# A change to a kernel

A Trainium2 kernel in raw Bass. Each change is traced through the code before it is run; then its result is given, and at the end why.

## The inputs

From the reference program:

~~~python
D_MODEL = 1024
BATCH = 1
SEQ = 512
DEPTH = 2
N_EVEN = (DEPTH + 1) // 2
N_ODD = DEPTH // 2
HEAD_DIM = 64
D_CONV_A = D_MODEL // 2
N_FOX_HEADS = (D_MODEL // 2) // HEAD_DIM
D_FOX = N_FOX_HEADS * HEAD_DIM
SHORT_CONV_WIDTH = 3
CONFORMER_CONV_WIDTH = 31
BLOCK_Q = 128
_FF_RAW = -(-8 * D_MODEL // 3)
D_FF = -(-_FF_RAW // 256) * 256
RMS_EPS = 1e-6
LN_EPS = 1e-5
OFF_GB = 0
OFF_GC = OFF_GB + D_CONV_A
OFF_XA = OFF_GC + D_CONV_A
OFF_Q = OFF_XA + D_CONV_A
OFF_K = OFF_Q + D_FOX
OFF_V = OFF_K + D_FOX
OFF_F = OFF_V + D_FOX
D_IN_EVEN = OFF_F + N_FOX_HEADS
N_A_LAYERS = DEPTH // 2
N_B_LAYERS = DEPTH - N_A_LAYERS
HG_EXPAND = 128
HG_HEADS = D_MODEL // HG_EXPAND
HG_DV = D_MODEL // HG_HEADS
HG_CHUNK = 32
ATT_HEAD_DIM = 64
ATT_Q_HEADS = D_MODEL // ATT_HEAD_DIM
ATT_KV_HEADS = 2
ATT_GROUP = ATT_Q_HEADS // ATT_KV_HEADS
WINDOW = 128
D_FF_2 = 2816
CONV_WIDTH = 3
EPS = 1e-6
F32 = jnp.float32
_drawn_inputs = setup_inputs
def setup_inputs(seed=0):
    out = dict(first_inputs(seed))
    for name, value in second_inputs(seed + 1).items():
        if name != "x":
            out[name + "_2"] = value
    return out
def setup_inputs(seed=0):
    import zlib
    import numpy as np
    out = dict(_drawn_inputs(seed))
    spreads = {}
    factors = {'b_pw1': 4.04,
     'ln_b': 4.315,
     'hg_norm_2': 6.962,
     'hg_lb_logits_2': 8.0,
     'hg_out_norm_2': 8.0,
     'kv_norm_2': 8.0,
     'attn_norm_2': 8.0,
     'attn_sinks_2': 8.0,
     'ffn_norm_2': 5.213,
     'ffn_conv_b_2': 8.0,
     'final_norm_2': 2.837}
    for name, (base, spread) in spreads.items():
        noise = np.random.default_rng([zlib.crc32(name.encode()), seed]).standard_normal(out[name].shape)
        drawn = base * np.exp(spread * noise) if base else spread * noise
        out[name] = __import__('jax').numpy.asarray(drawn.astype(out[name].dtype))
    for name, factor in factors.items():
        out[name] = (out[name] * factor).astype(out[name].dtype)
    return out
~~~

## The kernel

This version passes the check below. Parts that the changes do not touch are left out, as marked.

~~~python
from contextlib import ExitStack
import concourse.bass as bass
from concourse import mybir
F32 = mybir.dt.float32
F32R = mybir.dt.float32r
U32 = mybir.dt.uint32
ALU = mybir.AluOpType
ACT = mybir.ActivationFunctionType
AX_X = mybir.AxisListType.X
P = 128
T = 512
D = 1024
KC = D // P
# ... lines 14 to 20 left out
SHORT_TAPS, LONG_TAPS, FFN_TAPS = 3, 31, 3
RMS_EPS, LN_EPS = 1e-6, 1e-5
LOW_ROW = 32
NEVER = -1e30
LEVELS = (1, 2, 4, 8, 16, 32, 64)
FINE = 6
# ... lines 27 to 40 stand in the diff
HT = T // 2
PAIRS = KC // 2
SLOT_PARTS = (
    ("a_q", 4), ("a_k", 4), ("a_v", 4), ("a_conv", 12), ("a_out", 8), ("a_ffn_in", 2 * FC), ("a_ffn_out", FC),
    ("b_in", 16), ("b_out", 8), ("b_ffn_in", 2 * FC), ("b_ffn_out", FC),
# ... lines 46 to 48 left out
def starts(parts):
    at, out = 0, {}
    for name, n in parts:
        out[name] = at
        at += n
    return out, at
SLOT, N_SLOTS = starts(SLOT_PARTS)
VEC_PARTS = (
    ("mix_pre", 16), ("mix_post", 16), ("ffn_pre", 16), ("ffn_post", 16),
    ("w_forget", KC * FOX_HEADS), ("b_forget", 1), ("short_conv", SHORT_TAPS * 4),
    ("b_pw1", 16), ("w_dw", LONG_TAPS * KC), ("b_dw", KC), ("ln_g", KC), ("ln_b", KC), ("b_pw2", KC),
# ... lines 60 to 63 left out
VEC, N_VEC = starts(VEC_PARTS)
# ... lines 65 to 68 left out
SQ, _ = starts([(s, KC) for s in ORDER])
LATE = ("a_post", "a_fpost", "b_post", "b_fpost", "final")
POSTS = LATE[:4]
ACC, _ = starts([(s, KC - 2 if s == "final" else 3 + 2 * 4 if s in POSTS else KC - 1) for s in STATS])
SUM, _ = starts([(s, 2 if s in POSTS else 1) for s in STATS])
USED, _ = starts([(s, KC) for s in DIRECT])
RS, _ = starts([(s, HG_HEADS if s == "c_head" else 2 if s in POSTS else 1) for s in ORDER])
SPLITS = ("a_pre", "a_gate", "a_fpre", "b_pre", "b_ln", "b_fpre", "c_pre", "c_out", "c_fpre", "d_kv", "d_q", "d_fpre")
HALVED = ("a_fpre", "b_pre", "b_fpre", "c_pre")
SPLIT, _ = starts([(s, 4 if s == "a_gate" else 2 * KC if s in HALVED else KC) for s in SPLITS])
VALUE, _ = starts([("a_gate", 4), ("b_ln", KC), ("c_out", KC)])
TOK, _ = starts([(s, 1) for s in ("a_pre", "c_pre")])
RESID, _ = starts([(s, KC) for s in ("a_mix", "a_ffn", "b_mix", "b_ffn", "c_mix", "c_ffn", "d_mix", "d_ffn")])
MADE_IN = ("a_mix", "a_ffn", "b_mix", "b_ffn")
NORMED, _ = starts([(s, KC) for s in MADE_IN])
MADE, _ = starts([(s, KC + 4) for s in MADE_IN])
OUT_HALF, _ = starts([(s, 3 if "ffn" in s else 2) for s in MADE_IN])
FULL, _ = starts([(s, 3 if s in "ab" else 6) for s in "abcd"])
HID, _ = starts([(s, FC) for s in "abcd"])
CONVG, _ = starts([(s, 2 * FC) for s in "cd"])
BOUNDARY = {
    "a_post": ("a_mix", "mix_post", 0, "a_fpre"), "a_fpost": ("a_ffn", "ffn_post", 0, "b_pre"),
    "b_post": ("b_mix", "mix_post", KC, "b_fpre"), "b_fpost": ("b_ffn", "ffn_post", KC, "c_pre"),
}
# ... lines 93 to 102 stand in the diff
            return where.enter_context(nc.sbuf_tensor(name, shape, dt))
        def sem(name):
            return ctx.enter_context(nc.semaphore(name))
        h = sb("h", [P, KC, T], F32)
# ... lines 107 to 115 left out
        ut = sb("ut", [P, 2, T], F32)
# ... lines 117 to 120 left out
        ident = identity[:, :]
# ... lines 122 to 143 left out
        with ExitStack() as conf:
            by = sb("by", [P, KC, T], F32, conf)
            bshift = sb("bshift", [P, T], F32, conf)
            bsum = sb("bsum", [P, T], F32, conf)
            bmean = sb("bmean", [P, T], F32, conf)
# ... lines 149 to 159 stand in the diff
            with ExitStack() as qk:
                cq = sb("cq", [P, HG_HEADS, T], F32, qk)
                ck = sb("ck", [P, HG_HEADS, T], F32, qk)
            ccat_hi = sb("ccat_hi", [P, KC, T], F32R, hgrn)
# ... lines 164 to 186 left out
        banks = ctx.enter_context(nc.psum_tensor("bank", [P, 8, T], F32))
        bank = [banks[:, i, :] for i in range(8)]
        STAT, TOK_STAT = bank[4], bank[5]
        agc, ay, ac = sq[:, 0, :], sq[:, 1, :], acc[0:FOX_HEADS, :]
        raw_landed = [sem(f"raw_landed{j}") for j in range(RING)]
        hi_ready, w_ready, slot_done = sem("hi_ready"), sem("w_ready"), sem("slot_done")
        x_landed = [sem(f"x_landed{c}") for c in range(KC)]
        gain_landed, vec_landed, consts_landed, mask_landed, dist_landed = (sem(n) for n in (
            "gain_landed", "vec_landed", "consts_landed", "mask_landed", "dist_landed"))
        acc_ready, sum_full, scaled_ready, t2_ready = sem("acc_ready"), sem("sum_full"), sem("scaled_ready"), sem("t2_ready")
        wf_ready = sem("wf_ready")
        consts_made = sem("consts_made")
        sq_ready, sq_used, rs_ln, rs_ready = sem("sq_ready"), sem("sq_used"), sem("rs_ln"), sem("rs_ready")
        ut_ready, uh_ready, u_ready = sem("ut_ready"), sem("uh_ready"), sem("u_ready")
        made_ready, out_half, normed, h_ready, gain_ready = (sem(n) for n in (
            "made_ready", "out_half", "normed", "h_ready", "gain_ready"))
        out_full = sem("out_full")
        gate_ready, ht_ready, hh_ready, hid_ready = sem("gate_ready"), sem("ht_ready"), sem("hh_ready"), sem("hid_ready")
        gconv0_ready, gconv_ready = sem("gconv0_ready"), sem("gconv_ready")
        scaled_out, y_ready, yp_ready, y_stored = (sem(n) for n in ("scaled_out", "y_ready", "yp_ready", "y_stored"))
        a_evac, f_full, f_read, f_exp, f_ln, logf, c_ready = (sem(n) for n in (
            "a_evac", "f_full", "f_read", "f_exp", "f_ln", "logf", "c_ready"))
        gc_evac, gc_ready, z_ready, sconv = sem("gc_evac"), sem("gc_ready"), sem("z_ready"), sem("sconv")
        qk_evac, qkh_ready, qkl_ready, f_evac, c_high, c_low, zeroed, rounded = (sem(n) for n in ("qk_evac", "qkh_ready", "qkl_ready", "f_evac", "c_high", "c_low", "zeroed", "rounded"))
        tok_full, tok_ln, tok_ready = sem("tok_full"), sem("tok_ln"), sem("tok_ready")
        scores_ready, max_ready, exp_ready, inv_ready, p_ready = (sem(n) for n in (
            "scores_ready", "max_ready", "exp_ready", "inv_ready", "p_ready"))
        pt_full, pt_ready, o_ready, oh_ready, ol_ready = (sem(n) for n in (
# ... lines 215 to 220 stand in the diff
            sem(n) for n in ("shift_full", "shift_ready", "b_sums", "b_squares", "mean_full", "mean_ready", "msq_ready",
                             "var_full", "var_ready", "xc_ready", "yn_ready"))
        lb_step, c_evac, c_sig, c_qkf, i_evac, g_evac, g_ready = (sem(n) for n in (
            "lb_step", "c_evac", "c_sig", "c_qkf", "i_evac", "g_evac", "g_ready"))
        level_full, level_kept, coarse_kept, upd, pv_part, far_full, far_kept, co_full, co_evac, cg_mul = (sem(n) for n in (
            "level_full", "level_kept", "coarse_kept", "upd", "pv_part", "far_full", "far_kept", "co_full", "co_evac", "cg_mul"))
        d_kv_evac, d_vt_full, d_kv_ready, dk_low, d_q_evac, dq_high, dq_low = (sem(n) for n in (
            "d_kv_evac", "d_vt_full", "d_kv_ready", "dk_low", "d_q_evac", "dq_high", "dq_low"))
        ds_full, ds_ready, ds_max, ds_m, ds_nm, ds_exp, ds_sink, ds_den, ds_p = (sem(n) for n in (
            "ds_full", "ds_ready", "ds_max", "ds_m", "ds_nm", "ds_exp", "ds_sink", "ds_den", "ds_p"))
        dpt_full, dpt_ready, do_ready, doh_ready, dol_ready = (sem(n) for n in (
            "dpt_full", "dpt_ready", "do_ready", "doh_ready", "dol_ready"))
        def col(name, i=0, n=1):
# ... lines 234 to 239 stand in the diff
            return bank[(0 if "f" in stat else 4) + 2 * half + pair]
        def stat_bank(stat, half):
            return bank[(4 if "f" in stat else 3) + half]
        def rows_of(e):
            return slice(64 * e, 64 * e + 64)
        def halves_of(tile):
            return ((rows_of(0), tile[:, ::3, :]), (rows_of(1), tile[:, 1:3, :]))
        def window_small(c):
            at = 32 * (c % 2)
            return tuple(small[:, at + 8 * i:at + 8 * i + 8] for i in range(4))
        def pre_gain(split, c):
            name, at = {"a_pre": ("mix_pre", 0), "b_pre": ("mix_pre", KC), "c_pre": ("hg_norm", 0), "d_kv": ("kv_norm", 0),
                        "d_q": ("attn_norm", 0), "a_fpre": ("ffn_pre", 0), "b_fpre": ("ffn_pre", KC),
                        "c_fpre": ("ffn_norm_2", 0), "d_fpre": ("ffn_norm_2", KC)}[split]
            return col(name, at + c)
        wf = vec[:, VEC["w_forget"]:VEC["w_forget"] + KC * FOX_HEADS].rearrange("p (k n) -> p k n", k=KC)\
            .unsqueeze(2).to_broadcast([P, KC, P // FOX_HEADS, FOX_HEADS])
        select_raw = ap[:, 2:4, :].rearrange("p a (b n) -> p (a b) n", n=P)
        B_ITEMS = conformer_order()
        def after(eng, s, n):
            if not (isinstance(n, int) and n <= 0):
                eng.wait_ge(s, n)
        def ffn_full(eng, l, n):
            half, c = n // 4, n % 4
            if c < 3:
                eng.wait_ge(out_full, FULL[l] + 3 * half + c + 1)
# ... lines 266 to 272 stand in the diff
            def load(s, j, n):
                sp.dma_start(raw[:, j, :], weights[n]).then_inc(raw_landed[j], 16)
            def load_x(c):
                sp.dma_start(h[:, c, :], x_t[:, c, :]).then_inc(x_landed[c], 16)
            sp.dma_start(vec[:, 0:KC], vectors[:, 0:KC]).then_inc(gain_landed, 16)
# ... lines 278 to 283 left out
            sp.dma_start(vec[:, KC:], vectors[:, KC:]).then_inc(vec_landed, 16)
            load(3, 3, 3)
            sp.dma_start(identity[:, :], squares[:, 0:P]).then_inc(consts_landed, 16)
            sp.dma_start(ap[:, 0, 0:P], squares[:, P:2 * P]).then_inc(consts_landed, 16)
            sp.dma_start(select_raw, select_d).then_inc(consts_landed, 16)
            def loads(a, b):
                with sp.Fori(a // RING, b // RING) as i:
                    for j in range(RING):
                        sp.wait_ge(slot_done, RING * (i - 1) + j + 1)
                        sp.dma_start(raw[:, j, :], weights[bass.ds(RING * i + j, 1)].rearrange("o p n -> p (o n)"))\
                          .then_inc(raw_landed[j], 16)
            def load_next(s):
                sp.wait_ge(slot_done, s - RING + 1)
                load(s, s % RING, s)
# ... lines 298 to 321 stand in the diff
                load_next(s)
            load_taps()
            for c in range(KC):
                for s in (first + RING + 2 * c, first + RING + 2 * c + 1):
                    load_next(s)
                shift_gated(c)
            last = first + RING + 2 * KC
# ... lines 329 to 333 left out
            for c in range(KC):
                if c in POOL_LAST:
                    sp.wait_ge(yp_ready, POOL_LAST.index(c) + 1)
                else:
                    sp.wait_ge(y_ready, DVE_LAST.index(c) + 1)
                sp.dma_start(out_t[:, c, :], m[:, c, :]).then_inc(y_stored, 16)
# ... lines 340 to 358 stand in the diff
                pool.tensor_tensor(m[:, c, :], m[:, c, :], rs[:, :], ALU.mult).then_inc(yp_ready, 1)
        @block.tensor
        def _(pe):
# ... lines 362 to 367 left out
            def chunk(s, i, out, xh, xl, ready=None, ks=range(KC)):
# ... lines 369 to 375 left out
                if ks[-1] == KC - 1:
                    last.then_inc(slot_done, 1)
            def two_chunks(s, outs, xh, xl, ready, ready_hi=None):
                pe.wait_ge(w_ready, s + 2)
                for k in range(KC):
# ... lines 381 to 390 left out
                    for e in range(2):
# ... lines 392 to 394 left out
                        if k == KC - 1:
                            last.then_inc(slot_done, 1)
            def token_major(s, banks, first, final, free=None):
                j = s % RING
                pe.wait_ge(w_ready, s + 1)
                for t in range(TT):
                    if free:
                        free(t)
                    for k in range(2):
                        xs = slice(t * P, (t + 1) * P)
                        kk = 2 * first + k
# ... lines 406 to 408 left out
                last.then_inc(slot_done, 1)
# ... lines 410 to 437 left out
            def post_sums(stat, half):
                to = stat_bank(stat, half)[:, tokens(half)]
# ... lines 440 to 477 left out
            def feed_forward(l):
                s0, s1 = SLOT[f"{l}_ffn_in"], SLOT[f"{l}_ffn_out"]
# ... lines 480 to 513 left out
                def back_halved(n, halves, between=None):
# ... lines 515 to 517 left out
                    for c in range(4):
                        if between and c == 1:
                            between()
                        for kk in range(2):
                            ws = [w[:, j, 512 * kk + P * c:512 * kk + P * (c + 1)] for w in (w_hi, w_lo)]
                            for half in halves:
                                out = half_bank(f"{l}_fpost", half, c // 2)[:, tokens(c % 2)]
                                xh, xl = (x[:, 2 * n + kk, tokens(half)] for x in (hid_hi, hid_lo))
                                first, final = n == 0 and kk == 0 and c % 2 == 0, n == HALF - 1 and kk == 1
# ... lines 527 to 568 left out
            def scores(hd):
                e, c = hd % 2, hd // 2
                for qb in range(TT):
# ... lines 572 to 577 left out
                    pe.matmul(s[:, 0:w], select[:, hd:hd + 1].to_broadcast([P, P]), ac2[:, 0:w], start=False, stop=False)
                    pe.matmul(s[:, qb * P:w], ident_r[:, :], causal[:, :], start=False, stop=True).then_inc(scores_ready, 1)
            def attend(hd, between):
                pe.wait_ge(p_ready, 4 * hd + 4)
                for kt in range(TT):
                    for qb in range(kt, TT):
                        last = pe.transpose(bank[4 + kt][:, qb * P:(qb + 1) * P], ap[:, qb, kt * P:(kt + 1) * P], ident)
# ... lines 585 to 588 left out
                for kt in range(TT):
                    pe.wait_ge(pt_ready, 4 * hd + kt + 1)
                    for half, qbs in FOX_HALVES[kt]:
                        q = slice(qbs[0], qbs[-1] + 1, max(qbs[-1] - qbs[0], 1))
                        o = bank[3][rows_of(half), :].rearrange("p (b n) -> p b n", n=P)[:, q, :]
                        of = apt[:, kt, :].rearrange("p (b n) -> p b n", n=P)[:, q, :]
                        last = pe.matmul(o, av[:, kt, hd * FOX_DIM:(hd + 1) * FOX_DIM], of, start=(kt == 0), stop=(kt == qbs[-1]))
                        if kt == qbs[-1]:
                            last.then_inc(o_ready, 1)
            def conv_slot(n, ks=range(KC)):
# ... lines 599 to 601 left out
                elif n < 3:
                    pe.wait_ge(a_evac, TT)
                elif kind == 0:
                    pe.wait_ge(gc_evac, c)
                elif kind == 1:
# ... lines 607 to 623 left out
                    pe.wait_ge(ol_ready, 4 * (k - 3))
            pe.wait_ge(z_ready, 4)
            halved_out("a_post", "a_out", acat_hi, acat_lo, fox_ready)
            feed_forward("a")
# ... lines 628 to 655 stand in the diff
            pe.wait_ge(b_squares, KC - 2)
            pe.matmul(bank[7][:, :], ones[:, :], acc[:, :], start=True, stop=False)
            pe.wait_ge(xc_ready, KC)
            pe.matmul(STAT[:, :], ones[:, :], by[:, KC - 1, :], start=False, stop=True).then_inc(mean_full, 1)
# ... lines 660 to 667 left out
            def value_slot(n):
                def free(t):
                    if n == 0:
                        pe.wait_ge(c_evac, 2 * KC)
                    elif n == 4:
# ... lines 673 to 693 left out
            for g in range(2):
                for lv in range(N_LEVEL):
# ... lines 696 to 698 left out
                    for e in range(4):
# ... lines 700 to 710 left out
                        for t in range(TT):
# ... lines 712 to 717 left out
                            for at in range(0, P, step):
                                queries = cq[:, hd, t * P + at:t * P + at + step]\
                                    .rearrange("p (b two s) -> p b two s", two=2, s=mm)[:, :, 1, :]
                                to = slice((t * P + at) // 2, (t * P + at + step) // 2)
# ... lines 722 to 807 left out
            def window_values(c):
# ... lines 809 to 812 left out
                for n in range(TT):
                    pe.wait_ge(dpt_ready, 4 * c + n + 1)
                    first = 0 if n else 1
# ... lines 816 to 856 left out
        def _(act):
# ... lines 858 to 908 left out
            def keep(stat, n, src, t):
                _, gain, at, _ = BOUNDARY[stat]
                bias = shifted_gain[:, n:n + 1] if stat == "b_post" else 0.0
# ... lines 912 to 971 left out
            def feed_forward(l, second):
                s0, s1 = SLOT[f"{l}_ffn_in"], SLOT[f"{l}_ffn_out"]
# ... lines 974 to 1030 left out
            act.activation(ac2[:, :], ones[:, 0:1].to_broadcast([P, T]), ACT.Copy, scale=0.0).then_inc(zeroed, 1)
            first_slots(0, "a_pre")
            for n in range(8):
# ... lines 1034 to 1036 left out
                for e in range(2):
                    if n < 4:
                        act.activation(aq[rows_of(e), n, e, :], ut[rows_of(e), n % 2, :], ACT.Copy).then_inc(qkh_ready, 1)
                    else:
                        for to in range(2):
                            act.activation(ak_hi[rows_of(to), n - 4, e, :], ut[rows_of(e), n % 2, :], ACT.Copy).then_inc(qkh_ready, 1)
            act.wait_ge(f_read, 1)
            f8 = slice(0, FOX_HEADS)
# ... lines 1045 to 1048 left out
            act.activation(ap[f8, 1, :], ap[f8, 1, :], ACT.Ln, bias=1.0).then_inc(f_ln, 1)
# ... lines 1050 to 1052 left out
            act.activation(ac2[0:FOX_HEADS, :], ac[:, :], ACT.Copy).then_inc(c_high, 1)
            for n in range(1, 4):
                slot_over(SLOT["a_v"] + n)
            for t in range(TT):
                if t == 0:
                    act.wait_ge(tok_ready, TOK["a_pre"] + 1)
                act.activation(av[:, t, :], bank[t][:, :], ACT.Copy, scale=rs_tok[:, t:t + 1]).then_inc(a_evac, 1)
            nmax, rsum = small[:, 0:8], small[:, 8:16]
            for hd in range(FOX_HEADS):
                for qb in range(TT):
                    w, i = (qb + 1) * P, 4 * (hd % 2) + qb
                    act.wait_ge(max_ready, 4 * hd + qb + 1)
                    after(act, pt_full, 4 * hd)
                    act.activation(ap[:, qb, 0:w], bank[4 + qb][:, 0:w], ACT.Exp, bias=nmax[:, i:i + 1],
# ... lines 1067 to 1074 left out
                for kt in range(TT):
                    act.wait_ge(pt_full, 4 * hd + kt + 1)
                    after(act, o_ready, 2 * hd)
                    act.activation(apt[:, kt, kt * P:T], bank[4 + kt][:, kt * P:T], ACT.Copy).then_inc(pt_ready, 1)
                conv_over(slots[-1])
                act.wait_ge(o_ready, 2 * hd + 2)
                to = acat_hi[rows_of(hd % 2), 4 + hd // 2, :].rearrange("p (b n) -> p b n", n=P)
                found = bank[3][:, :].rearrange("p (b n) -> p b n", n=P)
                for (_, dst), (r, src) in zip(halves_of(to), halves_of(found)):
                    act.activation(dst, src[r], ACT.Copy).then_inc(oh_ready, 1)
# ... lines 1085 to 1088 left out
            def square_made(c):
                act.wait_ge(xc_ready, c + 1)
                if c >= 2:
                    act.wait_ge(b_squares, max(c - 2, 1))
                act.activation(sq[:, c % 2, :], by[:, c, :], ACT.Square).then_inc(sq_ready, 1)
# ... lines 1094 to 1113 stand in the diff
            act.activation(bmean[:, :], STAT[:, :], ACT.Copy, scale=1.0 / D).then_inc(mean_ready, 1)
            act.wait_ge(var_ready, 1)
            root("b_var", src=bvar, scale=1.0, e=1)
            act.preload_act_table_set("silu_and_others")
            for c in range(KC):
# ... lines 1119 to 1121 left out
                for dst, done in ((by_hi[:, c, :], uh_ready), (ut[:, v % 2, :], ut_ready)):
                    act.activation(dst, by[:, c, :], ACT.Silu, bias=col("ln_b", c), scale=col("ln_g", c)).then_inc(done, 1)
# ... lines 1124 to 1132 left out
            for n in range(16):
# ... lines 1134 to 1137 left out
                if n % 2:
                    act.activation(cq[:, c, :], ut[:, c % 2, :], ACT.Sigmoid).then_inc(c_sig, 1)
# ... lines 1140 to 1142 left out
            def value_over(n):
                if n % 4 < 3:
                    slot_over(SLOT["c_i"] + n)
                else:
                    half = slice(512 * (n // 4), 512 * (n // 4) + 512)
                    act.wait_ge(slot_done, SLOT["c_i"] + n + 1)
                    for t in range(TT):
                        act.activation(cv[:, t, half], bank[t][:, :], ACT.Copy, scale=rs_tok[:, t:t + 1]).then_inc(i_evac, 1)
# ... lines 1151 to 1155 left out
            def head_norm(hd):
# ... lines 1157 to 1161 left out
                root("c_head", hd, src, 1.0 / P, to=rs_head)
                high_of("c_out", hd, ccat_hi[:, hd, :])
            def keep_coarse(g, lv):
                mm = LEVELS[lv - 1]
                for e in range(0, 4, 2):
                    act.wait_ge(level_full, 4 * (8 * g + lv) + e + 2)
                    for at in range(0, P, 2 * mm):
                        kept = ca[at:at + mm, e:e + 2, :].rearrange("p e (t q) -> p e t q", q=P)[:, :, :, at + mm:at + 2 * mm]
                        found = banks[at:at + mm, 4 + e:6 + e, 0:T // 2]\
                            .rearrange("p e (t q) -> p e t q", q=P // 2)[:, :, :, at // 2:at // 2 + mm]
                        ins = act.activation(kept, found, ACT.Copy)
                    ins.then_inc(coarse_kept, 1)
# ... lines 1174 to 1278 left out
        def _(dve):
# ... lines 1280 to 1383 left out
            def feed_forward(l, second):
                s0 = SLOT[f"{l}_ffn_in"]
                def at(t, j, i):
# ... lines 1387 to 1491 left out
            dve.scalar_tensor_tensor(out=ap[f8, 2, :], in0=ap[f8, 0, :], scalar=0.0, in1=ap[f8, 1, :],
                                     op0=ALU.min, op1=ALU.subtract).then_inc(logf, 1)
            dve.memset(ap[f8, 3, :], 1.0).then_inc(logf, 1)
            dve.wait_ge(logf, 2)
            dve.tensor_tensor_scan(ac[:, :], ap[f8, 3, :], ap[f8, 2, :], 0.0, ALU.mult, ALU.add).then_inc(c_ready, 1)
# ... lines 1497 to 1499 left out
            dve.tensor_tensor(ac2[LOW_ROW:LOW_ROW + FOX_HEADS, :], ac[:, :], ac2[f8, :].bitcast(F32), ALU.subtract).then_inc(c_low, 1)
# ... lines 1501 to 1503 left out
            for hd in range(FOX_HEADS):
                o4 = 4 * (hd % 2)
                for qb in range(TT):
                    dve.wait_ge(scores_ready, 4 * hd + qb + 1)
                    dve.tensor_reduce(nmax[:, o4 + qb:o4 + qb + 1], bank[4 + qb][:, 0:(qb + 1) * P], AX_X, ALU.max,
# ... lines 1509 to 1516 left out
                for n in range(hd * 12 // 8, (hd + 1) * 12 // 8):
                    c, kind = n // 3, n % 3
                    dve.wait_ge(slot_done, SLOT["a_conv"] + n + 1)
                    if kind == 0:
                        after(dve, z_ready, c)
# ... lines 1522 to 1524 left out
                    if kind == 1:
                        dve.wait_ge(gc_ready, c + 1)
                        after(dve, sconv, 4 * c)
                        dve.tensor_tensor(az[:, SHORT_TAPS - 1:], agc[:, :], bank[1][:, :], ALU.mult).then_inc(z_ready, 1)
                        dve.wait_ge(z_ready, c + 1)
                        after(dve, ut_ready, VALUE["a_gate"] + c if c else 0)
                        for i, tap in enumerate((2, 1, 0)):
                            w = col("short_conv", tap * 4 + c)
                            if i == 0:
                                ins = dve.tensor_scalar(ay[:, :], az[:, tap:tap + T], w, None, ALU.mult)
                            else:
                                dve.wait_ge(sconv, 4 * c + i)
                                ins = dve.scalar_tensor_tensor(out=ay[:, :], in0=az[:, tap:tap + T], scalar=w,
                                                               in1=ay[:, :], op0=ALU.mult, op1=ALU.add)
                            ins.then_inc(sconv, 1)
# ... lines 1540 to 1549 left out
                for i, ((_, h_), (_, l_), (r, src)) in enumerate(zip(halves_of(hi), halves_of(lo), halves_of(found))):
                    dve.wait_ge(oh_ready, 2 * hd + i + 1)
                    dve.tensor_tensor(l_, src[r], h_.bitcast(F32), ALU.subtract).then_inc(ol_ready, 1)
            halved_out("a_post", "a_out")
# ... lines 1554 to 1561 stand in the diff
                    dve.wait_ge(b_sums, c - 1)
                first = by[:, 0, :] if c == 1 else bsum[:, :]
                dve.tensor_tensor(bsum[:, :], first, by[:, c, :], ALU.add).then_inc(b_sums, 1)
            def squares_of(c):
                dve.wait_ge(sq_ready, SQ["b_var"] + c + 1)
                if c > 1:
                    dve.wait_ge(b_squares, c - 1)
                dve.tensor_tensor(acc[:, :], sq[:, 0, :] if c == 1 else acc[:, :], sq[:, c % 2, :], ALU.add).then_inc(b_squares, 1)
            def shifted(c):
                if c == 0:
# ... lines 1572 to 1580 stand in the diff
                    after(dve, bz_ready, n // 2 - 1)
# ... lines 1582 to 1598 stand in the diff
                    dve.wait_ge(xc_ready, n)
                    if n >= 2:
                        sums(n - 1)
                    if n >= 3:
# ... lines 1603 to 1606 left out
            dve.scalar_tensor_tensor(out=bvar[:, :], in0=bank[7][:, :], scalar=1.0 / D, in1=bshift[:, :],
                                     op0=ALU.mult, op1=ALU.subtract).then_inc(var_ready, 1)
            dve.wait_ge(mean_ready, 1)
            def centred(c):
                dve.wait_ge(xc_ready, c + 1)
                dve.tensor_tensor(by[:, c, :], by[:, c, :], bmean[:, :], ALU.subtract).then_inc(xc_ready, 1)
# ... lines 1613 to 1615 left out
            for c in range(KC + 2):
                if c < KC:
                    dve.wait_ge(xc_ready, KC + c + 1)
                    dve.tensor_tensor(by[:, c, :], by[:, c, :], rs[:, :], ALU.mult).then_inc(yn_ready, 1)
# ... lines 1620 to 1626 left out
            l0, l1, e0, e1 = col("lb_logits", 0, KC), col("lb_logits", KC, KC), small[:, 16:24], small[:, 24:32]
# ... lines 1628 to 1630 left out
            dve.tensor_tensor(e0, l0, top, ALU.subtract).then_inc(lb_step, 1)
            dve.tensor_tensor(e1, l1, top, ALU.subtract).then_inc(lb_step, 1)
            dve.wait_ge(lb_step, 4)
            dve.tensor_tensor(top, e0, e1, ALU.add).then_inc(lb_step, 1)
# ... lines 1635 to 1639 left out
            dve.tensor_scalar(rest, lb, -1.0, 1.0, ALU.mult, ALU.add).then_inc(lb_step, 1)
            dve.wait_ge(lb_step, 8)
            dve.wait_ge(rs_ready, RS["c_pre"] + 1)
            for n in range(17):
                if n < 16:
                    c = n // 2
                    dve.wait_ge(slot_done, SLOT["c_fq"] + n + 1)
                    if n % 2 and c >= 2:
                        dve.wait_ge(c_qkf, 3 * (c - 1))
                    dve.tensor_tensor(ut[:, c % 2, :] if n % 2 else cf[:, c, :], bank[n % 4][:, :], rs[:, :], ALU.mult)\
# ... lines 1650 to 1859 left out
    before = 0 if lv <= 1 else 2 + 6 * (lv - 2)
    return per_group * g + before + (pair + 1 if lv == 1 else 3 * pair + 2)
def kernel(**inputs):
# ... lines 1863 to 1895 left out
    vectors = np.concatenate([
# ... lines 1897 to 1905 left out
    squares = np.concatenate([np.eye(P), np.where(colm <= row, 0.0, NEVER),
# ... lines 1907 to 1918 left out
    for name, v in arrays.items():
        arrays[name] = v = np.ascontiguousarray(v)
        args.append(nc.dram_tensor(f"{name}_dram", v.shape, mybir.dt.from_np(v.dtype), kind="ExternalInput").ap())
    args.append(nc.dram_tensor("out_dram", (P, KC, T), F32, kind="ExternalOutput").ap())
# ... lines 1923 to 1926 left out
~~~

## The check

Each version is built for the chip and then run in the instruction-level simulator with its race detector on. The run must end, and the outputs must be finite and agree with the reference within bounds. A version can fail by a data race, a semaphore race, a deadlock, NaN or inf, wrong values, a read of memory that it has not written, or a refusal by the build. The simulator fills memory that was never written with NaN and refuses most reads of bytes that still belong to an earlier tile. The race detector takes semaphore waits and drains, with what follows from them, as order. Queue order serves between TensorE's matmuls and transposes, except in the row-tile case below; on another engine it does not order a compute instruction's write after an earlier compute instruction's read, whatever the distance. It also counts as data races, when nothing orders them, two engines on one PSUM bank and 32-partition quadrant, reads included; two matmuls from different row tiles of one tiling mode into one bank and quadrant; and two Pool instructions in which different Q7 cores both read or both write the same 16 partitions, the cores being counted from each operand's start partition. A wait on an engine's compute instruction covers its earlier compute instructions. Most reads of SBUF or PSUM bytes last written under another tensor's name are refused, padding included.

## Change 1, to the kernel above

~~~diff
--- before.py
+++ after.py
@@ -27,14 +27,23 @@
 RING = 4
 AHEAD = 3
 HALF = FC // 2
-SHIFTS = 4
-GROUPS = P // 32
-STEPS = (LONG_TAPS + SHIFTS - 1) // SHIFTS
-REACH = T + SHIFTS * (STEPS - 1)
-PADDED = REACH + SHIFTS
+PHASES = 4
+SHIFTS = 16
+CHANNELS = P // SHIFTS
+GROUPS = P // CHANNELS
+TAPS = SHIFTS - PHASES
+STEPS = 3
+COLS = T // PHASES
+LEAD = 32
+LAGS = SHIFTS // PHASES
+REACH = COLS + (STEPS - 1) * TAPS // PHASES
+LONG = REACH + LAGS - 1
+FIRST = LEAD - LONG_TAPS + 1 + PHASES - 1
+WINDOW_TAPS = (STEPS - 1) * TAPS + PHASES
 CONV_RING = 3
-CONV_LAG = 2
-LANDED = 16 * SHIFTS
+CONV_LAG = 3
+TILES = P // 32
+LANDED = 16 * LAGS
 DVE_LAST, POOL_LAST = (0, 1, 3, 4, 6), (2, 5, 7)
 FIRST_TAPS = 3
 DVE_SLOTS = 2
@@ -93,10 +102,15 @@
 def conformer_order():
     items = []
     for c in range(KC):
-        items += [("slot", 2 * c), ("slot", 2 * c + 1), ("gated", c)]
+        items.append(("slot", 2 * c))
+        if c > CONV_LAG:
+            items.append(("spread", c - CONV_LAG - 1))
+        items += [("slot", 2 * c + 1), ("gated", c)]
         if c >= CONV_LAG:
             items.append(("conv", c - CONV_LAG))
-    return items + [("conv", c) for c in range(KC - CONV_LAG, KC)]
+    for c in range(KC - CONV_LAG, KC - 1):
+        items += [("conv", c), ("spread", c - 1)]
+    return items + [("spread", KC - 2), ("conv", KC - 1), ("spread", KC - 1)]
 def build(nc, weights, vectors, squares, select_d, masks_d, x_t, out_t):
     with ExitStack() as ctx:
         def sb(name, shape, dt, where=ctx):
@@ -149,11 +163,14 @@
             bvar = sb("bvar", [P, T], F32, conf)
             by_hi = sb("by_hi", [P, KC, T], F32R, conf)
             with ExitStack() as gated:
-                bz = sb("bz", [P, CONV_RING, PADDED], F32, gated)
+                bz = sb("bz", [P, 2, PHASES, LONG], F32, gated)
                 bz4 = sb("bz4", [P, CONV_RING, GROUPS, REACH], F32, gated)
-                bw = sb("bw", [P, CONV_RING, GROUPS * STEPS, 32], F32, gated)
-                bwv = sb("bwv", [P, GROUPS * STEPS, KC], F32, gated)
-                eye = sb("eye", [P, 32], F32, gated)
+                bw = sb("bw", [P, CONV_RING, GROUPS, STEPS, 32], F32, gated)
+                bwv = sb("bwv", [P, GROUPS, WINDOW_TAPS, KC], F32, gated)
+                same = sb("same", [P, LAGS + 1, CHANNELS], F32, gated)
+                shift_of = sb("shift_of", [P, SHIFTS], F32, gated)
+                band = sb("band", [P, PHASES], F32, gated)
+                tap_mask = sb("tap_mask", [P, CHANNELS, PHASES], F32, gated)
                 ba = sb("ba", [P, 2, 2, T], F32, gated)
             by_lo = sb("by_lo", [P, KC, T], F32R, conf)
         with ExitStack() as hgrn:
@@ -215,6 +232,7 @@
             "pt_full", "pt_ready", "o_ready", "oh_ready", "ol_ready"))
         b_evac, b_sig, bz_ready, taps_zeroed, taps_landed, bw_ready, conv_full, conv_made = (sem(n) for n in (
             "b_evac", "b_sig", "bz_ready", "taps_zeroed", "taps_landed", "bw_ready", "conv_full", "conv_made"))
+        mask_step, y_kept, spread_full = sem("mask_step"), sem("y_kept"), sem("spread_full")
         bz_kept = sem("bz_kept")
         bz4_landed = [sem(f"bz4_landed{j}") for j in range(CONV_RING)]
         shift_full, shift_ready, b_sums, b_squares, mean_full, mean_ready, msq_ready, var_full, var_ready, xc_ready, yn_ready = (
@@ -234,6 +252,10 @@
             return vec[:, VEC[name] + i:VEC[name] + i + n]
         def window_bank(n, e):
             return bank[4 + 2 * e + n // 2][:, 2 * WINDOW * (n % 2):2 * WINDOW * (n % 2 + 1)]
+        def by_phase(x):
+            return x.rearrange("p (j r) -> p r j", r=PHASES)
+        def phase_bank():
+            return bank[7][:, :].rearrange("p (r j) -> p r j", r=PHASES)
         def tokens(half):
             return slice(HT * half, HT * half + HT)
         def half_bank(stat, half, pair):
@@ -266,7 +288,7 @@
             else:
                 eng.wait_ge(slot_done, SLOT[f"{l}_ffn_out"] + HALF * (half + 1))
             return bank[4 * (1 - half) + c]
-        gated_dram = nc.dram_tensor("gated_dram", (CONV_RING, P, PADDED), F32).ap()
+        gated_dram = nc.dram_tensor("gated_dram", (CONV_RING, GROUPS, CHANNELS * PHASES, LONG), F32).ap()
         block = ctx.enter_context(nc.Block())
         @block.sync
         def _(sp):
@@ -298,24 +320,22 @@
             def load_taps():
                 sp.wait_ge(taps_zeroed, 1)
                 for i in range(SHIFTS):
-                    to = slice(32 * i, 32 * i + 32)
-                    sp.dma_start(eye[to, :], squares[0:32, 0:32]).then_inc(taps_landed, 16)
-                    for g in range(GROUPS):
-                        first = VEC["w_dw"] + i * KC
-                        steps = (LONG_TAPS - 1 - i) // SHIFTS + 1
-                        of = vectors[32 * g:32 * g + 32, VEC["w_dw"]:VEC["w_dw"] + LONG_TAPS * KC]\
-                            .rearrange("p (t c) -> p t c", c=KC)[:, i::SHIFTS, :]
-                        sp.dma_start(bwv[to, g * STEPS:g * STEPS + steps, :], of).then_inc(taps_landed, 16)
+                    a, r = i // PHASES, i % PHASES
+                    k0, k1 = max(0, FIRST - i), min(WINDOW_TAPS, LONG_TAPS + FIRST - i)
+                    tap = i + k0 - FIRST
+                    of = vectors[:, VEC["w_dw"] + tap * KC:VEC["w_dw"] + (tap + k1 - k0) * KC].rearrange("(g c) n -> c g n", c=CHANNELS)
+                    to = bwv[32 * a + r:32 * a + 32:PHASES, :, k0:k1, :].rearrange("c g k n -> c g (k n)")
+                    sp.dma_start(to, of).then_inc(taps_landed, 16)
             def shift_gated(c):
                 b = c % CONV_RING
                 sp.wait_ge(bz_ready, c + 1)
+                sp.dma_start(gated_dram[b].rearrange("g (c r) j -> (g c) r j", r=PHASES), bz[:, c % 2, :, :]).then_inc(bz_kept, 16)
+                sp.wait_ge(bz_kept, 16 * (c + 1))
                 if c >= CONV_RING:
-                    sp.wait_ge(conv_full, GROUPS * (c - CONV_RING + 1))
-                sp.dma_start(gated_dram[b], bz[:, b, :]).then_inc(bz_kept, 16)
-                sp.wait_ge(bz_kept, 16 * (c + 1))
-                for i in range(SHIFTS):
-                    of = gated_dram[b].rearrange("(g p) t -> p g t", p=32)[:, :, i:i + REACH]
-                    sp.dma_start(bz4[32 * i:32 * i + 32, b, :, :], of).then_inc(bz4_landed[b], 16)
+                    sp.wait_ge(conv_full, TILES * (c - CONV_RING + 1))
+                for a in range(LAGS):
+                    of = gated_dram[b].rearrange("g m j -> m g j")[:, :, a:a + REACH]
+                    sp.dma_start(bz4[32 * a:32 * a + 32, b, :, :], of).then_inc(bz4_landed[b], 16)
             first = SLOT["b_in"]
             loads(RING, first - first % RING)
             for s in range(first - first % RING, first + RING):
@@ -340,19 +360,8 @@
             sp.wait_ge(y_stored, 16 * KC)
         @block.gpsimd
         def _(pool):
-            def tap_blocks(c):
-                b = c % CONV_RING
-                if c >= CONV_RING:
-                    pool.wait_ge(conv_full, GROUPS * (c - CONV_RING + 1))
-                rows = bwv[:, :, c:c + 1].to_broadcast([P, GROUPS * STEPS, 32])
-                cols = eye[:, :].unsqueeze(1).to_broadcast([P, GROUPS * STEPS, 32])
-                pool.tensor_tensor(bw[:, b, :, :], rows, cols, ALU.mult).then_inc(bw_ready, 1)
             pool.wait_ge(slot_done, SLOT["b_in"])
-            pool.memset(bwv[:, :, :], 0.0).then_inc(taps_zeroed, 1)
-            pool.wait_ge(taps_landed, 16 * SHIFTS * (GROUPS + 1))
-            pool.wait_ge(slot_done, SLOT["b_in"] + 4)
-            for c in range(KC):
-                tap_blocks(c)
+            pool.memset(bwv[:, :, :, :], 0.0).then_inc(taps_zeroed, 1)
             pool.wait_ge(rs_ready, RS["final"] + 1)
             for c in POOL_LAST:
                 pool.wait_ge(scaled_out, c + 1)
@@ -628,28 +637,41 @@
             halved_in("a_fpost", SLOT["b_in"])
             def depthwise(c):
                 b = c % CONV_RING
-                out = bank[5 + b]
+                out = bank[5 + c % 2]
                 pe.wait_ge(bw_ready, c + 1)
                 pe.wait_ge(bz4_landed[b], LANDED * (c // CONV_RING + 1))
-                if c == CONV_RING:
+                after(pe, y_kept, c - 1)
+                for i in range(GROUPS // TILES):
+                    for q in range(STEPS):
+                        at = q * TAPS // PHASES
+                        for g in range(TILES):
+                            last = pe.matmul(out[32 * g:32 * g + 32, i * COLS:(i + 1) * COLS], bw[:, b, TILES * i + g, q, :],
+                                             bz4[:, b, TILES * i + g, at:at + COLS], start=(q == 0), stop=(q == STEPS - 1))
+                            if q == STEPS - 1 and i == GROUPS // TILES - 1:
+                                last.then_inc(conv_full, 1)
+            def spread(c):
+                pe.wait_ge(y_kept, c + 1)
+                if c == 1:
                     pe.wait_ge(conv_made, 1)
-                elif c > CONV_RING:
-                    pe.wait_ge(xc_ready, c - CONV_RING + 1)
-                for q in range(STEPS):
-                    for g in range(GROUPS):
-                        last = pe.matmul(out[32 * g:32 * g + 32, :], bw[:, b, g * STEPS + q, :],
-                                         bz4[:, b, g, SHIFTS * q:SHIFTS * q + T], start=(q == 0), stop=(q == STEPS - 1))
-                        if q == STEPS - 1:
-                            last.then_inc(conv_full, 1)
+                elif c > 1:
+                    pe.wait_ge(xc_ready, c)
+                for r in range(PHASES):
+                    for i in range(GROUPS // TILES):
+                        last = pe.matmul(bank[7][32 * i:32 * i + 32, r * COLS:(r + 1) * COLS], ident[:, PHASES - 1 - r::PHASES],
+                                         ut[:, c % 2, i * COLS:(i + 1) * COLS], start=True, stop=True)
+                        if r == PHASES - 1:
+                            last.then_inc(spread_full, 1)
             for what, n in B_ITEMS:
                 if what == "slot" and n >= 4:
                     pe.wait_ge(b_evac, n - 3)
                     chunk(SLOT["b_in"] + n, 0, bank[n % 4][:, :], u_hi, u_lo)
-                    if n == 2 * CONV_LAG + 3:
+                    if n == 2 * CONV_LAG + 4:
                         pe.wait_ge(conv_made, 1)
                         pe.matmul(STAT[:, :], ones[:, :], by[:, 0, :], start=True, stop=True).then_inc(shift_full, 1)
                 elif what == "conv":
                     depthwise(n)
+                elif what == "spread":
+                    spread(n)
             pe.wait_ge(shift_ready, 1)
             pe.wait_ge(b_sums, KC - 2)
             pe.matmul(STAT[:, :], ones[:, :], bsum[:, :], start=True, stop=False)
@@ -1094,20 +1116,23 @@
             for what, n in B_ITEMS:
                 if what == "slot" and n >= 3:
                     slot_over(SLOT["b_in"] + n)
-                    c = n // 2 - CONV_LAG - 1
-                    if n % 2 == 0 and c >= 1:
-                        square_made(c - 1)
                 elif what == "gated":
                     act.wait_ge(b_evac, 2 * n + 2)
                     act.activation(ba[:, n % 2, 1, :], ba[:, n % 2, 1, :], ACT.Sigmoid, bias=col("b_pw1", KC + n)).then_inc(b_sig, 1)
-                elif what == "conv" and n == 0:
-                    act.wait_ge(conv_full, GROUPS)
-                    act.activation(by[:, 0, :], bank[5][:, :], ACT.Identity, bias=col("b_dw", 0)).then_inc(conv_made, 1)
-                elif what == "conv" and n == 1:
+                elif what == "conv":
+                    act.wait_ge(conv_full, TILES * (n + 1))
+                    after(act, spread_full, TILES * (n - 1))
+                    act.activation(ut[:, n % 2, :], bank[5 + n % 2][:, :], ACT.Copy).then_inc(y_kept, 1)
+                elif n == 0:
+                    act.wait_ge(spread_full, TILES)
+                    act.activation(by_phase(by[:, 0, :]), phase_bank(), ACT.Identity, bias=col("b_dw", 0)).then_inc(conv_made, 1)
+                elif n == 1:
                     act.wait_ge(shift_full, 1)
                     act.activation(bshift[:, :], STAT[:, :], ACT.Copy, scale=1.0 / P).then_inc(shift_ready, 1)
+                elif n < KC - 1:
+                    square_made(n - 2)
             log_table()
-            for c in range(KC - CONV_LAG - 2, KC):
+            for c in range(KC - 3, KC):
                 square_made(c)
             act.wait_ge(mean_full, 1)
             act.activation(bshift[:, :], STAT[:, :], ACT.Square, scale=1.0 / D).then_inc(msq_ready, 1)
@@ -1554,8 +1579,20 @@
             feed_forward("a", None)
             halved_ffn_out("a")
             dve.tensor_tensor(shifted_gain[:, :], col("mix_post", KC, KC), col("b_pw2", 0, KC), ALU.mult).then_inc(gain_ready, 1)
-            dve.memset(bz[:, :, 0:LONG_TAPS - 1], 0.0)
-            dve.memset(bz[:, :, LONG_TAPS - 1 + T:], 0.0)
+            dve.memset(bz[:, :, :, 0:LEAD // PHASES], 0.0)
+            dve.memset(bz[:, :, :, LEAD // PHASES + COLS:], 0.0)
+            spots = ident.rearrange("p (a c r) -> p a c r", a=LAGS, r=PHASES)
+            dve.tensor_reduce(same[:, 0:LAGS, :], spots, AX_X, ALU.add).then_inc(mask_step, 1)
+            dve.tensor_reduce(shift_of[:, :].rearrange("p (a r) -> p a r", r=PHASES), spots.rearrange("p a c r -> p a r c"),
+                              AX_X, ALU.add).then_inc(mask_step, 1)
+            dve.wait_ge(mask_step, 2)
+            dve.tensor_reduce(same[:, LAGS, :], same[:, 0:LAGS, :].rearrange("p a c -> p c a"), AX_X, ALU.add).then_inc(mask_step, 1)
+            for r in range(PHASES):
+                s0 = PHASES - 1 - r
+                dve.tensor_reduce(band[:, r:r + 1], shift_of[:, s0:s0 + TAPS], AX_X, ALU.add).then_inc(mask_step, 1)
+            dve.wait_ge(mask_step, 3 + PHASES)
+            dve.tensor_tensor(tap_mask[:, :, :], same[:, LAGS, :].unsqueeze(2).to_broadcast([P, CHANNELS, PHASES]),
+                              band[:, :].unsqueeze(1).to_broadcast([P, CHANNELS, PHASES]), ALU.mult).then_inc(mask_step, 1)
             dve.wait_ge(rs_ready, RS["b_pre"] + 1)
             def sums(c):
                 if c > 1:
@@ -1572,9 +1609,22 @@
                     dve.wait_ge(shift_ready, 1)
                     dve.tensor_tensor(by[:, 0, :], by[:, 0, :], bshift[:, :], ALU.subtract).then_inc(xc_ready, 1)
                     return
-                dve.wait_ge(conv_full, GROUPS * (c + 1))
-                dve.scalar_tensor_tensor(out=by[:, c, :], in0=bank[5 + c % CONV_RING][:, :], scalar=col("b_dw", c),
-                                         in1=bshift[:, :], op0=ALU.add, op1=ALU.subtract).then_inc(xc_ready, 1)
+                dve.wait_ge(spread_full, TILES * (c + 1))
+                dve.scalar_tensor_tensor(out=by_phase(by[:, c, :]), in0=phase_bank(), scalar=col("b_dw", c),
+                                         in1=by_phase(bshift[:, :]), op0=ALU.add, op1=ALU.subtract).then_inc(xc_ready, 1)
+            def tap_blocks(c):
+                b = c % CONV_RING
+                if c == 0:
+                    dve.wait_ge(taps_landed, 16 * SHIFTS)
+                    dve.wait_ge(mask_step, 4 + PHASES)
+                if c >= CONV_RING:
+                    dve.wait_ge(conv_full, TILES * (c - CONV_RING + 1))
+                for q in range(STEPS):
+                    full = [P, GROUPS, CHANNELS, PHASES]
+                    ins = dve.tensor_tensor(bw[:, b, :, q, :].rearrange("p g (c r) -> p g c r", r=PHASES),
+                                            bwv[:, :, TAPS * q:TAPS * q + PHASES, c].unsqueeze(2).to_broadcast(full),
+                                            tap_mask[:, :, :].unsqueeze(1).to_broadcast(full), ALU.mult)
+                ins.then_inc(bw_ready, 1)
             for what, n in B_ITEMS:
                 if what == "slot":
                     dve.wait_ge(slot_done, SLOT["b_in"] + n + 1)
@@ -1582,17 +1632,23 @@
                     dve.tensor_tensor(ba[:, n // 2 % 2, n % 2, :], bank[n % 4][:, :], rs[:, :], ALU.mult).then_inc(b_evac, 1)
                     if n % 2 == 0 and n:
                         low_over(SLOT["b_in"] + n)
+                    if n % 2 == 0 and n >= 4:
+                        tap_blocks(n // 2 - 2)
                 elif what == "gated":
-                    if n >= CONV_RING:
-                        dve.wait_ge(bz_kept, 16 * (n - CONV_RING + 1))
+                    if n >= 2:
+                        dve.wait_ge(bz_kept, 16 * (n - 1))
                     dve.wait_ge(b_evac, 2 * n + 1)
                     dve.wait_ge(b_sig, n + 1)
-                    dve.scalar_tensor_tensor(out=bz[:, n % CONV_RING, LONG_TAPS - 1:LONG_TAPS - 1 + T], in0=ba[:, n % 2, 0, :],
-                                             scalar=col("b_pw1", n), in1=ba[:, n % 2, 1, :], op0=ALU.add, op1=ALU.mult)\
+                    to = bz[:, n % 2, :, LEAD // PHASES:LEAD // PHASES + COLS].rearrange("p r j -> p j r")
+                    value, gate = (ba[:, n % 2, i, :].rearrange("p (j r) -> p j r", r=PHASES) for i in range(2))
+                    dve.scalar_tensor_tensor(out=to, in0=value, scalar=col("b_pw1", n), in1=gate, op0=ALU.add, op1=ALU.mult)\
                        .then_inc(bz_ready, 1)
                     if n:
                         low_over(SLOT["b_in"] + 2 * n + 1)
-                elif n >= 1:
+                    if n == KC - 1:
+                        tap_blocks(KC - 2)
+                        tap_blocks(KC - 1)
+                elif what == "spread" and n >= 1:
                     if n == 1:
                         shifted(0)
                     shifted(n)
~~~

### Trace

1. The diff, hunk by hunk.
   - Constants: PHASES 4, SHIFTS 16, CHANNELS 8, GROUPS 16, TAPS 12, STEPS 3, COLS 128, LAGS 4, REACH 134, LONG 137, FIRST 5, WINDOW_TAPS 28, CONV_LAG 3, TILES 4, LANDED 64.
   - `conformer_order`: adds "spread" items.
   - Buffers: `bz`, `bw` and `bwv` change shape. `eye` becomes `same`, `shift_of`, `band`, `tap_mask`.
   - Semaphores `mask_step`, `y_kept`, `spread_full`; helpers `by_phase`, `phase_bank` (bank 7); `gated_dram` reshaped.
   - Sync: `load_taps`, `shift_gated`, with the `conv_full` wait moved down.
   - Pool: `tap_blocks` removed, the memset stays.
   - TensorE: `depthwise` on banks 5 and 6, new `spread` on bank 7.
   - ScalarE: evacuates convs to `ut`, moves `square_made`.
   - VectorE: builds masks, `tap_blocks` and `shifted`, and writes `bz` by phase.

2. Does the convolution still compute the same taps? `bz[..., r, j]` holds z(4j+r-32). The zero columns are 0..7 and 136, the data columns 8..135. Partition 32a+4c+r of `bz4` holds z(4j+s-32), with s=4a+r. Step q reads from column 3q, giving position 4j+12q+s-32. Stationary column 4c+r' is picked by `ident[:, PHASES - 1 - r::PHASES]` for phase r=3-r', hence output time 4j+3-r'. The causal tap is therefore 12q+s+r'-5. The weight used is `bwv` at k=12q+r', loaded with tap = s+k-5, which agrees. `band[r']` admits s=3-r'+u for u=0..11, so the tap is 12q+u-2, running -2..33 with each value once. Values outside 0..30 meet the memset zeros: s=0 loads k=5..27, s=15 loads k=0..20. All 31 taps are counted once.

3. Is channel order preserved by `spread`? Conv group 4i+g writes rows 32g..32g+31, columns 128i onward. The spread output row m in block 32i comes from row 4m+3-r, so m=8g+c and the channel is 32i+8g+c. `gated_dram`'s `(g c)` gives 8G+c with G=4i+g, the same. Phase blocks of 128 columns match `phase_bank`, and `by_phase` puts them back at 4j+r.

4. Masks. `spots` summed over r gives `same[:, 0:4]`; over c it gives `shift_of`. The count reaches 2 and is waited. Then one reduction and four bands make 7, waited as `3 + PHASES`; `tap_mask` makes 8, waited in `tap_blocks(0)`. The largest band slice is 3:15 of 16. Every byte is written before its read. `identity` landed long before, since earlier TensorE transposes use it and VectorE waits on their successors.

5. Are the new operands legal? `tap_blocks` uses three free dimensions (16, 8, 4), which the Trainium skill's DVE operand page allows if its "3-D patterns" count free dimensions. All start at partition 0. Each `tensor_tensor` reads SBUF only. The tap DMA steps partitions by 4 in dim 0 alone. Matmul outputs start at 0, 32, 64 and 96 with K=128, so they are column tiles, not row tiles.

6. PSUM bits. In `depthwise` the loop on i is outermost; each quadrant finishes q=0..2 for its 128 columns before the next i starts with `start`. The Trainium skill's PSUM page says that clears bits, not data, so finished columns stay. `spread` uses only single matmuls.

7. Bank hand-offs. Conv c reuses the bank of c-2 after `y_kept` c-1. Spread 1 waits `conv_made` 1; spread c waits `xc_ready` c, which is `shifted(c-1)`. `ut[n%2]` is rewritten after `spread_full` 4(n-1): n=2 needs 4 and n=7 needs 24. The later mean sum in bank 7 waits `b_squares` 6, which VectorE raises after `shifted(7)`.

8. Can it deadlock? First: conv 0 follows slot 7, needs `bw_ready` 1 (VectorE at slot 4) and 64 on `bz4_landed[0]`. Middle: `tap_blocks(3)` at slot 10 waits `conv_full` 4, already issued; slot 10's STAT matmul waits `conv_made`, made from spread 0 after slot 8. Last: `tap_blocks(7)` at gated 7 waits 20 (conv 4), which needs only `bw_ready` 5 and `y_kept` 3. Sync at c=7 waits the same conv 4. The final order is conv 5, spread 4, conv 6, spread 5, spread 6, conv 7, spread 7. Spread 6 needs `xc_ready` 6 from spread 5, and ScalarE's `square_made(4)` needs `b_squares` 2, raised in VectorE's spread 4. No cycle appears.

9. Square counts: spreads 2..6 make squares 0..4 and the tail makes 5..7, eight in all. VectorE's square line inside `if n >= 3` is left out, but b_squares arithmetic fits index n-2.

10. `bz` and `bw` reuse. Gated n waits `bz_kept` 16(n-1), the store of n-2. `tap_blocks(c)` waits `conv_full` 4(c-2), conv c-3. `bz4` is refilled after that same conv. All close by semaphores.

11. Is `gated_dram[b]` overwritten safely? Its store for c=3 now precedes the `conv_full` wait, while the c=0 loads read the same DRAM slot. `bz_ready` 4 does not follow conv 0, so that path gives no order. However, Sync waited `bz_kept` 32 and 48 beforehand, on stores issued after those c=0 loads on the same queue. The store has 128 outer rows and the loads 32, so both use k=16 engines. The Trainium skill's DMA page says a later descriptor's completion on one engine and queue guarantees that earlier ones finished reading. The full count over all 16 therefore covers the loads. Whether the detector credits that to a DMA queue, as with "A wait on an engine's compute instruction covers its earlier compute instructions", is the open point.

12. Space grows per partition from 45,888 to 63,248 bytes within `gated`. The total cannot be formed, as many allocations are left out.

13. Weighing: arithmetic, counts and banks close. The riskiest access is the early `gated_dram[b]` store, closed by `sp.wait_ge(bz_kept, 16 * (c + 1))` of the preceding trips. If that is not credited, a data race on DRAM would come first. The forecast is a pass, with that reservation.

Verdict before the run: it passes the check (chance of passing: 64 in 100).

### Result

The version deadlocked.

~~~text
DeadlockException: Deadlock detected!
simulate(): machine quiescent with 49 timeline(s) still parked — deadlock:
  core 0 I-10978: parked on SemWait { wait: SyncWait { sync_type: semaphore, id: 191, ant_name: Some("spread_full"), wait_mode: sem_ge_imm, wait_value: Some(4), wait_reg: None }, receive_overhead_ns: 8 }
  core 0 I-13486: parked on SemWait { wait: SyncWait { sync_type: semaphore, id: 182, ant_name: Some("b_sig"), wait_mode: sem_ge_imm, wait_value: Some(1), wait_reg: None }, receive_overhead_ns: 7 }
  core 0 I-154: parked on SemWait { wait: SyncWait { sync_type: semaphore, id: 183, ant_name: Some("bz_ready"), wait_mode: sem_ge_imm, wait_value: Some(1), wait_reg: None }, receive_overhead_ns: 0 }
[cut]
~~~

## Trying a fix

The message, cut after three entries, shows waits for `spread_full` 4, `b_sig` 1 and `bz_ready` 1. These are ScalarE before spread 0, VectorE in gated 0, and Sync in `shift_gated(0)`. ScalarE's item loop sends only slots with n >= 3 to its first branch. Item ("slot", 0) falls through to the added `elif n == 0:` and waits `spread_full` 4. Spread 0 needs conv 0, which needs `bz_ready`, then `b_sig`, which ScalarE has not raised. Slots 1 and 2 would likewise enter the `shift_full` branch and `square_made(0)`. The repair tests the item's kind in all three added branches; guarding only the first would let slot 0 fall on to `elif n < KC - 1:` and `square_made(-2)`. TensorE and VectorE already name "spread", so they need no change.

~~~diff
--- before.py
+++ after.py
@@ -1124,11 +1124,11 @@
                     after(act, spread_full, TILES * (n - 1))
                     act.activation(ut[:, n % 2, :], bank[5 + n % 2][:, :], ACT.Copy).then_inc(y_kept, 1)
-                elif n == 0:
+                elif what == "spread" and n == 0:
                     act.wait_ge(spread_full, TILES)
                     act.activation(by_phase(by[:, 0, :]), phase_bank(), ACT.Identity, bias=col("b_dw", 0)).then_inc(conv_made, 1)
-                elif n == 1:
+                elif what == "spread" and n == 1:
                     act.wait_ge(shift_full, 1)
                     act.activation(bshift[:, :], STAT[:, :], ACT.Copy, scale=1.0 / P).then_inc(shift_ready, 1)
-                elif n < KC - 1:
+                elif what == "spread" and n < KC - 1:
                     square_made(n - 2)
             log_table()
~~~

Slots 0 to 2 now do nothing in this ScalarE loop, so gated 0 raises `b_sig` and the chain to conv 0 opens. Spread 0 and spread 1 keep their work, spreads 2 to 6 make squares 0 to 4, and the tail makes 5 to 7, eight in all. The patch takes no space. The remaining risk is a fault that the block hid, above all a DRAM race from the early `gated_dram[b]` store; the counts otherwise close. Chance of passing: 77 in 100.

The patched version passed the check.

The run confirms that with the kind tests the check ends in a pass, with no race reported on the early `gated_dram[b]` store that the forecast feared; the patched version was not run on a chip. The patch cures the fault: it adds no wait and gives up no part of the change. No run tested the tests for `n == 1` and `n < KC - 1` alone, so the need for those two rests on the code.

## Why change 1 failed

In an `if`/`elif` chain, an item refused by a bounded test is offered to the later branches until one takes it, so a branch that tests only the index takes items of any kind that reach it. The rule comes from the code. Before the change, `elif what == "conv" and n == 0:` and its twin for 1 kept slots out. The Trainium skill's page on hangs lists unsatisfiable semaphore waits as a cause, so a chip would hang as well (not run).

The trace in hindsight. Step 8 went wrong. It asked whether the change can deadlock but began at "conv 0 follows slot 7", taking for granted that ScalarE passes slots 0 to 2 without action. It never ran ScalarE's branch chain on the first item, `("slot", 0)`.

Step 9 made the same assumption: it counted eight squares, "spreads 2..6" and the tail, though slot 2 also satisfies `elif n < KC - 1:`. Step 13's claim that the counts close rests on steps 8 and 9 and falls with them.

Step 8 also says conv 4 needs "only" `bw_ready` 5 and `y_kept` 3; it needs `bz4_landed[1]` at 128 too. Step 7 calls the later sum in bank 7 a mean sum, but its operand is `acc`, the sum of squares. Step 12's two totals leave out `ba`, which is also in `gated` and takes 8,192 bytes per partition in both versions; the growth of 17,360 bytes is right.

The DRAM hand-off that step 11 left open stands unchanged in the patched version, and the check did not object to it there. Within one queue of one DMA engine a later packet's write comes after an earlier packet's read, which is the order that step 11 relies on.

To carry over. When a branch chain over tagged items is rewritten, run each engine's chain on the first items of every kind. An item that fails a bound such as `n >= 3` falls through to the first later `elif` whose test it meets, and a test of the index alone does not keep it out by kind.
